# A change to a kernel

A Trainium2 kernel in raw Bass. Each change is traced through the code before it is run; then its result is given, and at the end why.

## The inputs

From the reference program:

~~~python
D_MODEL = 1024
BATCH = 1
SEQ = 1024
DEPTH = 1
CHUNK = 64
Q_BLOCK = 128
MLA_WIDTH = D_MODEL // 2
MLA_V_DIM = 64
MLA_HEADS = MLA_WIDTH // MLA_V_DIM
MLA_QK_NOPE = 64
MLA_QK_ROPE = 32
MLA_Q_RANK = D_MODEL // 4
MLA_KV_RANK = D_MODEL // 8
ROPE_THETA = 10000.0
GDN_WIDTH = D_MODEL // 4
GDN_HEAD_DIM = 64
GDN_HEADS = GDN_WIDTH // GDN_HEAD_DIM
GDN_CONV = 4
POOL_WIDTH = D_MODEL - MLA_WIDTH - GDN_WIDTH
POOL_WINDOWS = (2, 4, 8, 16)
POOL_GROUPS = 4
POOL_GROUP_DIM = POOL_WIDTH // POOL_GROUPS
MIX_WIDTH = MLA_WIDTH + GDN_WIDTH + POOL_WIDTH
IN_SIZES = (MLA_Q_RANK, MLA_KV_RANK, MLA_QK_ROPE, GDN_WIDTH, GDN_WIDTH, GDN_WIDTH, GDN_WIDTH, GDN_HEADS, GDN_HEADS, POOL_WIDTH)
IN_PROJ_DIM = sum(IN_SIZES)
N_GROUPS = 4
EXPERTS_PER_GROUP = 8
N_EXPERTS = N_GROUPS * EXPERTS_PER_GROUP
TOP_K = 2
EXPERT_FF = D_MODEL // 4
MOE_BLOCK = 128
DEEPNORM_ALPHA = (2 * DEPTH) ** 0.25
DEEPNORM_BETA = (8 * DEPTH) ** -0.25
LN_EPS = 1e-5
RMS_EPS = 1e-6
F32 = jnp.float32
def setup_inputs(seed=0):
    out = dict(first_inputs(seed))
    for name, value in second_inputs(seed + 1).items():
        if name != "x":
            out[name + "_2"] = value
    return out
def setup_inputs(seed=0):
    import zlib
    import numpy as np
    out = dict(_drawn_inputs(seed))
    spreads = {}
    factors = {'mla_q_norm': 8.0,
     'mla_kv_norm': 6.065,
     'gdn_out_norm': 3.46,
     'pool_scale': 3.654,
     'router_b_group': 8.0,
     'router_b_expert': 8.0,
     'ffn1_norm_2': 2.93,
     'mix_norm_2': 4.642,
     'na_rpb_2': 8.0,
     'ssm_lam_re_2': 64.0,
     'ssm_lam_im_2': 18.203,
     'ssm_log_dt_2': 18.929,
     'ssm_b_re_2': 35.968,
     'ssm_b_im_2': 37.375,
     'ssm_c_re_2': 35.597,
     'ssm_c_im_2': 35.936,
     'ssm_glu_b_2': 64.0,
     'ffn2_norm_2': 3.345,
     'ple_norm_2': 51.744}
    for name, (base, spread) in spreads.items():
        noise = np.random.default_rng([zlib.crc32(name.encode()), seed]).standard_normal(out[name].shape)
        drawn = base * np.exp(spread * noise) if base else spread * noise
        out[name] = __import__('jax').numpy.asarray(drawn.astype(out[name].dtype))
    for name, factor in factors.items():
        out[name] = (out[name] * factor).astype(out[name].dtype)
    return out
~~~

## The kernel

This version passes the check below. Parts that the changes do not touch are left out, as marked.

~~~python
import math
from contextlib import ExitStack
import concourse.bass as bass
from concourse import mybir
P = 128
F32 = mybir.dt.float32
F32R = mybir.dt.float32r
I32 = mybir.dt.int32
U32 = mybir.dt.uint32
ALU = mybir.AluOpType
ACT = mybir.ActivationFunctionType
AX = mybir.AxisListType.X
SEQ, D = 1024, 1024
TT = SEQ // P
KT = D // P
NW = 512
UPTO = ""
class Steps:
    def __init__(self, eng, sem, at=0):
        self.eng, self.sem, self.at, self.n = eng, sem, at, 0
# ... lines 21 to 29 left out
class Stage:
# ... lines 31 to 38 left out
    def sb(self, name, shape, dt=F32):
        return self.ctx.enter_context(self.nc.sbuf_tensor(f"{self.name}_{name}", shape, dt))
    def both(self, name, shape):
        return in_both_types(self.nc, self.ctx, f"{self.name}_{name}", shape)
    def ps(self, name, shape, dt=F32):
        return self.ctx.enter_context(self.nc.psum_tensor(f"{self.name}_{name}", shape, dt))
    def sem(self, name):
        self.sems.append(self.nc.alloc_semaphore(f"{self.name}_{name}"))
        return self.sems[-1]
def stage_modulation(nc, I, mod):
    CH = 6 * D // NW
    SL = 4
    with Stage(nc, "mod") as s:
# ... lines 52 to 56 left out
        acc = s.ps("acc", [P, SL, NW])
        c_in, b_in, act_c, rep_c, ones_c = (s.sem(x) for x in ("c_in", "b_in", "act_c", "rep_c", "ones_c"))
        w_in = [s.sem(f"w_in{j}") for j in range(SL)]
        w_free, acc_ready, acc_free = s.sem("w_free"), s.sem("acc_ready"), s.sem("acc_free")
# ... lines 61 to 101 left out
def stage_features(nc, name, src, dst, ident, scale=None, bias=None, spread=False):
# ... lines 103 to 152 left out
        acc = s.ps("acc", [P, NW])
# ... lines 154 to 175 left out
GH, GD = 4, 64
# ... lines 177 to 180 left out
def stage_projections(nc, I, hT, ident, kc, lat, zab, gqkv, yT):
    NC = 8
    with Stage(nc, "proj") as s:
# ... lines 184 to 295 left out
        def _(dve):
# ... lines 297 to 301 left out
            for j in range(NC):
# ... lines 303 to 314 left out
                else:
# ... lines 316 to 324 left out
                    bufs = s_bufs
                    cur = cin
                    for n, (r, sh) in enumerate(plan):
# ... lines 328 to 330 left out
                        last = nxt
# ... lines 332 to 396 left out
def stage_delta_rule(nc, gqkv, M, lv, g, beta, gc, egc, kdf, rs, o_tok):
    W = GH * P
    with Stage(nc, "delta") as s:
# ... lines 400 to 408 left out
        S = s.sb("S", [GD, GH, GD])
# ... lines 410 to 500 left out
        def _(dve):
            dve.sem_inc(m["s_sb"], 1)
            dve.sem_inc(m["tile_done"], 1)
            with dve.Fori(0, TT) as i:
# ... lines 505 to 531 left out
                        dve.tensor_tensor(XT[:], bc(M["ident"], full), LT[:, 0], ALU.subtract)
                        dve.tensor_tensor(X[:], bc(M["ident"], full), bank[0][:], ALU.subtract).then_inc(m["x_sb"], 1)
# ... lines 534 to 549 left out
                while st.n < N_DVE:
                    dve.sem_inc(chain, 1)
                    st.n += 1
                dve.wait_ge(m["tile_done"], i + 2)
def stage_delta_out(nc, I, o_tok, zab, yg):
    with Stage(nc, "dout") as s:
# ... lines 556 to 565 left out
        def _(act):
            act.activation(sq[:], o_tok[:], ACT.Square).then_inc(sq_ready, 1)
            act.activation(sz[:], zab[:, :, 0:GW], ACT.Silu).then_inc(silu, 1)
# ... lines 569 to 619 left out
def stage_latent_attention(nc, I, cT, rope, kr, ident, y_tok, y_dram, filler):
    scale = QKD ** -0.5
    with Stage(nc, "mla") as s:
# ... lines 623 to 631 left out
        s_ps, nm_sb, p_sb, pT_ps, pT_a, pT_d, o_ps, y_sb, chain, achain = (s.sem(n) for n in (
            "s_ps", "nm_sb", "p_sb", "pT_ps", "pT_a", "pT_d", "o_ps", "y_sb", "chain", "achain"))
        filled = s.sem("filled")
        tiles = lambda x, w: x[:, :].rearrange("p (t c) -> p t c", t=TT)[:, :, 0:w]
        block = s.ctx.enter_context(nc.Block())
        @block.sync
        def _(sp):
            sp.dma_start(wq[:], I["mla_w_uq"][0].rearrange("(k p) n -> p k n", p=P)).then_inc(w_in, 16)
            sp.dma_start(wkv[:], I["mla_w_ukv"][0]).then_inc(w_in, 16)
            rows = y_dram.rearrange("(b p) d -> p b d", p=P)
            for b in range(0, BLOCKS, 8):
                sp.dma_start(rows[:, b:b + 8], filler.unsqueeze(1).broadcast_to([P, 8, D])).then_inc(filled, 16)
# ... lines 644 to 648 left out
        def _(pe):
            pe.wait_ge(w_in, 32)
            pe.wait_ge(kr_set, 1)
            with pe.Fori(0, HEADS) as h:
                pe.wait_ge(y_sb, h * TT + 1)
# ... lines 654 to 675 left out
                for b in range(TT):
# ... lines 677 to 687 left out
                    if b >= 2:
                        pe.wait_ge(y_sb, h * TT + b)
# ... lines 690 to 694 left out
        def _(act):
            with act.Fori(0, HEADS) as h:
# ... lines 697 to 699 left out
                act.copy(qs[:, :, 0:NOPE], tiles(A[0], NOPE)).then_inc(qk_sb, 1)
# ... lines 701 to 710 left out
        def _(dve):
            dve.sem_inc(y_sb, 1)
            N = 5 + 3 * TT
            with dve.Fori(0, HEADS) as h:
# ... lines 715 to 734 left out
                for b in range(TT):
# ... lines 736 to 745 left out
                    else:
                        dve.sem_inc(pT_d, 1)
                    dve.wait_ge(o_ps, h * TT + b + 1)
                    dve.tensor_scalar(y_tok[:, b, bass.ds(h * VD, VD)], A[3][:, (b % 2) * NW:(b % 2) * NW + VD],
                                      rinv[:, b % 2], None, ALU.mult).then_inc(y_sb, 1)
# ... lines 751 to 753 left out
def stage_mix_out(nc, I, yT, gate, v, nmean, ss):
    with Stage(nc, "mixout") as s:
        w = s.sb("w", [P, KT, D])
        tmp, junk = s.sb("tmp", [P, 2, D]), s.sb("junk", [P, D])
        sm = s.sb("sum", [P, TT])
        acc = s.ps("acc", [P, 2, D])
        w_in, x_in, acc_ready, acc_free, v_ready, sum_ready, mean_ready, chain, sq_done = (s.sem(n) for n in (
# ... lines 761 to 767 left out
        def _(pe):
            pe.wait_ge(w_in, 16)
            for t in range(TT):
                if t >= 2:
                    pe.wait_ge(acc_free, t - 1)
# ... lines 773 to 776 left out
                mm.then_inc(acc_ready, 1)
        @block.vector
        def _(dve):
            dve.wait_ge(x_in, 16)
            for t in range(TT):
                dve.wait_ge(acc_ready, t + 1)
                dve.scalar_tensor_tensor(out=tmp[:, t % 2], in0=gate, scalar=1.0, in1=acc[:, t % 2],
                                         op0=ALU.add, op1=ALU.mult).then_inc(acc_free, 1)
                dve.wait_ge(acc_free, t + 1)
# ... lines 786 to 795 left out
def moments(act, v, v_ready, sm, sum_ready, nmean, mean_ready, junk, chain, ss):
    st = Steps(act, chain)
    for t in range(TT + 1):
        if t < TT:
# ... lines 800 to 806 left out
            act.sem_inc(sum_ready, 1)
# ... lines 808 to 856 left out
FF = 256
BLOCKS = (SEQ * TOPK + NE * (P - 1) + P - 1) // P
# ... lines 859 to 982 left out
            st(dve.tensor_scalar(bef[:, BLOCKS + 1:], pend[0:1, NE - 1:], 1.0 / P, 1.0, ALU.mult, ALU.subtract))
            st(dve.tensor_copy(be[:], bef[:]))
            st(dve.tensor_scalar(be[:, BLOCKS:], be[:, BLOCKS:], 1, None, ALU.logical_shift_right))
def stage_experts(nc, I, M, h_dram, idx_dram, be, y_dram):
    with Stage(nc, "moe") as s:
        idx = s.sb("idx", [P, BLOCKS], I32)
# ... lines 989 to 995 stand in the diff
            "idx_in", "ix_set", "turn_ps", "xT_sb", "gu_ps", "sg_sb", "hh_sb", "th_ps", "hT_sb", "y_ps", "y_sb"))
        gathers = s.sem("gathers")
        gu_in, d_in, x_in, y_out = ([s.sem(f"{n}{j}") for j in range(2)] for n in ("gu_in", "d_in", "x_in", "y_out"))
        block = s.ctx.enter_context(nc.Block())
        pairs = lambda eng: eng.value_load(be[0:1, BLOCKS:BLOCKS + 1], min_val=TT, max_val=BLOCKS // 2)
        last_pair = lambda eng: eng.value_load(be[0:1, BLOCKS + 1:BLOCKS + 2], min_val=TT - 1, max_val=BLOCKS // 2 - 1)
        ident = M["ident"]
        @block.sync
        def _(sp):
            sp.dma_start(idx[:], idx_dram.rearrange("(b p) a -> p (b a)", p=P)).then_inc(idx_in, 16)
            def load_gate_up(b, j):
                e = sp.value_load(be[0:1, bass.ds(b, 1)], min_val=0, max_val=NE - 1)
                sp.wait_ge(gu_ps, b + 1)
                for c, name in enumerate(("moe_w_gate", "moe_w_up")):
                    src = I[name][0][bass.ds(e, 1)].rearrange("a (p k) n -> p (a k) n", p=P)
                    sp.dma_start(wgu[:, j, :, c * FF:(c + 1) * FF], src).then_inc(gu_in[j], 16)
            def load_down(b, j):
                e = sp.value_load(be[0:1, bass.ds(b, 1)], min_val=0, max_val=NE - 1)
                sp.wait_ge(y_ps, b + 1)
                src = I["moe_w_down"][0][bass.ds(e, 1)].rearrange("a (k p) n -> p (a k) n", p=P)
                sp.dma_start(wd[:, j], src).then_inc(d_in[j], 16)
            last = last_pair(sp)
            load_gate_up(0, 0)
            with sp.Fori(0, last) as i:
# ... lines 1020 to 1022 left out
            load_gate_up(last * 2 + 1, 1)
            load_down(last * 2, 0)
            load_down(last * 2 + 1, 1)
        @block.gpsimd
        def _(pool):
            pool.wait_ge(idx_in, 16)
            n = pairs(pool)
            with pool.Fori(0, n) as i:
                for j in range(2):
# ... lines 1032 to 1034 left out
                    pool.sem_inc(gathers, 1)
# ... lines 1036 to 1038 left out
        def _(pe):
            pe.sem_inc(gu_ps, 2)
            pe.sem_inc(y_ps, 2)
            def turn_rows(j, times):
                pe.wait_ge(x_in[j], times * 16 + 16)
                for k in range(KT):
                    mm = pe.transpose(turn[:, k * P:(k + 1) * P], xg[:, j].rearrange("p (q k) -> p k q", k=KT)[:, k], ident)
                mm.then_inc(turn_ps, 1)
            def gate_up(b, j, times):
                pe.wait_ge(gu_in[j], times * 32 + 32)
                pe.wait_ge(xT_sb, b + 3)
# ... lines 1050 to 1065 stand in the diff
                for c in range(2):
                    for k in range(2):
                        mm = pe.matmul(yo[:, c * NW:(c + 1) * NW], hT[:, k], wd[:, j, k, c * NW:(c + 1) * NW], start=(k == 0), stop=(k == 1))
                mm.then_inc(y_ps, 1)
# ... lines 1070 to 1080 stand in the diff
                act.sem_inc(y_out[j], 1)
            act.sem_inc(y_sb, 1)
            act.sem_inc(xT_sb, 2)
# ... lines 1084 to 1095 stand in the diff
                act.wait_ge(y_sb, b * 2 + 3)
# ... lines 1097 to 1122 stand in the diff
        junk, sm = s.sb("junk", [P, D]), s.sb("sum", [P, TT])
        rows = [s.sem("rows0"), s.sem("rows1")]
        chain, v_ready, sum_ready, mean_ready, achain = (s.sem(n) for n in ("chain", "v_ready", "sum_ready", "mean_ready", "achain"))
        block = s.ctx.enter_context(nc.Block())
        @block.gpsimd
        def _(pool):
            for t in range(TT):
                if t >= 2:
                    pool.wait_ge(v_ready, t - 1)
                for c, dst in ((0, a), (1, b)):
                    pool.indirect_dma_start(out=dst[:, t % 2], out_offset=None, in_=y_dram, in_offset=bass.IndirectOffsetOnAxis(
                        ap=dest[:, c * TT + t:c * TT + t + 1], axis=0)).then_inc(rows[t % 2], 16)
        @block.vector
        def _(dve):
            st = Steps(dve, chain)
            for t in range(TT):
                j = t % 2
                dve.wait_ge(rows[j], 32 * (t // 2 + 1))
                st(dve.tensor_scalar(a[:, j], a[:, j], wts[:, t:t + 1], None, ALU.mult))
                st(dve.scalar_tensor_tensor(out=a[:, j], in0=b[:, j], scalar=wts[:, TT + t:TT + t + 1], in1=a[:, j], op0=ALU.mult, op1=ALU.add))
                st(dve.scalar_tensor_tensor(out=a[:, j], in0=gate, scalar=1.0, in1=a[:, j], op0=ALU.add, op1=ALU.mult))
# ... lines 1144 to 1155 left out
def stage_rms_features(nc, name, hT, gain, ones, uT, keep=None):
    with Stage(nc, name) as s:
# ... lines 1158 to 1160 left out
        acc = s.ps("acc", [P, SEQ])
# ... lines 1162 to 1165 left out
        def _(sp):
            sp.dma_start(g[:], gain.rearrange("(k p) -> p k", p=P)).then_inc(gin, 16)
            if keep is not None:
                sp.dma_start(keep, hT[:]).then_inc(kept, 16)
                sp.wait_ge(kept, 16)
        @block.scalar
        def _(act):
            for k in range(KT):
                if k >= 2:
                    act.wait_ge(sq_used, k - 1)
                act.activation(sq[:, k % 2], hT[:, k], ACT.Square).then_inc(sq_ready, 1)
# ... lines 1177 to 1186 left out
        def _(dve):
# ... lines 1188 to 1193 left out
            for k in range(KT):
                dve.scalar_tensor_tensor(out=uT[:, k], in0=hT[:, k], scalar=g[:, k:k + 1], in1=r[:],
                                         op0=ALU.mult, op1=ALU.mult).then_inc(done, 1)
def stage_linear(nc, name, groups, tiles, act_part, dve_part, steps=0, bufs=2, scratch=None):
    kt = sum(src.shape[1] for g in groups for _, src in g)
    n = len(groups)
    with Stage(nc, name) as s:
        w = s.sb("w", [P, 2, kt, P])
        tmp = s.sb("tmp", scratch) if scratch else None
        acc = s.ps("acc", [P, bufs, n, SEQ])
        w_in = [s.sem("w_in0"), s.sem("w_in1")]
        acc_ready, acc_free, act_ready, chain = (s.sem(x) for x in ("acc_ready", "acc_free", "act_ready", "chain"))
        per = sum(len(g) for g in groups)
        block = s.ctx.enter_context(nc.Block())
        @block.sync
        def _(sp):
            with sp.Fori(0, tiles // 2) as i:
                for j in range(2):
                    sp.wait_ge(acc_ready, i * 2 + j + 1)
                    k0 = 0
                    for g in groups:
# ... lines 1215 to 1219 left out
        def _(pe):
            pe.sem_inc(acc_ready, 2)
            with pe.Fori(0, tiles // 2) as i:
                for j in range(2):
                    b = j % bufs
                    pe.wait_ge(acc_free, i * 2 + j + 2)
                    pe.wait_ge(w_in[j], i * (16 * per) + 16 * per)
                    k0 = 0
                    for q, g in enumerate(groups):
# ... lines 1229 to 1237 left out
                    mm.then_inc(acc_ready, 1)
        @block.scalar
        def _(act):
            if act_part is not None:
                with act.Fori(0, tiles // 2) as i:
                    for j in range(2):
                        act.wait_ge(acc_ready, i * 2 + j + 3)
                        act.wait_ge(acc_free, i * 2 + j + bufs)
                        act_part(act, i * 2 + j, j, [acc[:, j % bufs, q] for q in range(n)], tmp).then_inc(act_ready, 1)
        @block.vector
        def _(dve):
            dve.sem_inc(acc_free, bufs + 1)
            with dve.Fori(0, tiles // 2) as i:
                for j in range(2):
                    st = Steps(dve, chain, at=(i * 2 + j) * steps)
                    dve.wait_ge(acc_ready, i * 2 + j + 3)
                    if act_part is not None:
                        dve.wait_ge(act_ready, i * 2 + j + 1)
                    dve_part(dve, i * 2 + j, j, [acc[:, j % bufs, q] for q in range(n)], tmp, st).then_inc(acc_free, 1)
                    assert st.n == steps
def tile_of(x, m):
    return x[:, bass.ds(m, 1), :].rearrange("p a t -> p (a t)")
def stage_split(nc, name, src, high, low):
    kt = src.shape[1]
    with Stage(nc, name) as s:
# ... lines 1263 to 1270 left out
                eng.wait_ge(up, k + 1)
                eng.tensor_tensor(low[:, k], src[:, k], high[:, k], ALU.subtract).then_inc(done, 1)
        @block.vector
        def _(dve):
            rest(dve, 0, low_a)
# ... lines 1276 to 1282 stand in the diff
    n = len(groups)
    with Stage(nc, name) as s:
        (w, wl), wh = s.both("w", [P, 2, kt, P]), s.sb("w_high", [P, 2, kh, P], F32R)
        tmp = s.sb("tmp", scratch) if scratch else None
        acc = s.ps("acc", [P, bufs, n, SEQ])
# ... lines 1288 to 1294 stand in the diff
        def _(sp):
            with sp.Fori(0, tiles // 2) as i:
                for j in range(2):
                    sp.wait_ge(acc_ready, i * 2 + j + 1)
                    k0 = 0
                    for g in groups:
# ... lines 1301 to 1305 left out
        def _(pool):
            with pool.Fori(0, tiles // 2) as i:
                for j in range(2):
                    pool.wait_ge(w_in[j], i * (16 * per) + 16 * per)
                    pool.sem_inc(begun, 1)
                    pool.tensor_copy(wh[:, j], w[:, j, 0:kh]).then_inc(w_high, 1)
                    pool.wait_ge(w_high, i * 2 + j + 1)
                    pool.tensor_tensor(wl[:, j, 0:kh], w[:, j, 0:kh], wh[:, j], ALU.subtract).then_inc(w_ready, 1)
        @block.tensor
        def _(pe):
            pe.sem_inc(acc_ready, 2)
# ... lines 1317 to 1326 stand in the diff
                                if not low:
                                    for c in range(2):
                                        cols = slice(c * NW, (c + 1) * NW)
                                        mm = pe.matmul(acc[:, b, q, cols], w[:, j, k], high[:, kk, cols], start=(k == k0), stop=(k == k0 + kg - 1))
                                    k += 1
                                    continue
# ... lines 1333 to 1337 left out
                                    cols = slice(c * NW, (c + 1) * NW)
                                    mm = pe.matmul(acc[:, b, q, cols], wl[:, j, k], high[:, kk, cols],
                                                   start=False, stop=(k == k0 + kg - 1))
                                k += 1
                        k0 += kg
                    mm.then_inc(acc_ready, 1)
# ... lines 1344 to 1352 stand in the diff
        def _(dve):
            dve.sem_inc(acc_free, bufs + 1)
            with dve.Fori(0, tiles // 2) as i:
                for j in range(2):
# ... lines 1357 to 1363 stand in the diff
    rows = lambda x: x.rearrange("(k p) n -> p k n", p=P)
    stage_split(nc, name + "_split", uT, uh, low)
    def silu_gate(act, m, j, acc, tmp):
        return act.activation(tile_of(aT, m), acc[0], ACT.Silu)
    def times_up(dve, m, j, acc, tmp, st):
        return dve.tensor_tensor(tile_of(aT, m), tile_of(aT, m), acc[1], ALU.mult)
    stage_split_linear(nc, name + "_in", [[(rows(wg), uh, low)], [(rows(wu), uh, low)]], FT, silu_gate, times_up)
    UN = FT // 2
    with Stage(nc, name + "_out") as s:
        (w, wl), wh = s.both("w", [P, 2, 2, NW]), s.sb("w_high", [P, 2, 2, NW], F32R)
        acc = s.ps("acc", [P, 4, SEQ])
        w_in = [s.sem("w_in0"), s.sem("w_in1")]
        w_high, w_ready, a_high, a_ready, used, acc_free, h_in = (s.sem(x) for x in (
            "w_high", "w_ready", "a_high", "a_ready", "used", "acc_free", "h_in"))
        begun = s.sem("begun")
        block = s.ctx.enter_context(nc.Block())
        down = rows(wd)
# ... lines 1381 to 1383 left out
        def units(eng, c, unit):
            unit(0, c * UN, c * UN // 2, c, True)
            with eng.Fori(0, UN // 2) as i:
# ... lines 1387 to 1396 left out
        def _(pool):
            pool.dma_start(hT[:], h_keep).then_inc(h_in, 16)
            for c in range(2):
                def halve(u, n, turn, j, first):
                    pool.wait_ge(w_in[j], turn * 16 + 16)
                    pool.sem_inc(begun, 1)
# ... lines 1403 to 1414 left out
        def _(dve):
# ... lines 1416 to 1418 left out
            def leave(c):
                dve.wait_ge(used, UN * (c + 1) + 2)
                dve.wait_ge(h_in, 16)
                for q in range(4):
                    k = 4 * c + q
                    dve.scalar_tensor_tensor(out=hT[:, k], in0=acc[:, q], scalar=0.5, in1=hT[:, k],
                                             op0=ALU.mult, op1=ALU.add).then_inc(acc_free, 1)
# ... lines 1426 to 1430 left out
        def _(pe):
            pe.sem_inc(used, 2)
            for c in range(2):
                def products(u, n, turn, j, first):
                    pe.wait_ge(w_ready, n + 1)
                    pe.wait_ge(a_ready, n + 1)
                    for q in range(4):
                        if c and first:
                            pe.wait_ge(acc_free, q + 1)
# ... lines 1440 to 1490 left out
GRID = 64
NAH, NAW = 8, 16
HD = 64
PAIRS = SEQ // (2 * GRID)
PADR = 128
EDGE, INNER = 14, 9
SLOTS = EDGE + INNER
def pair_window(p):
    rows = SEQ // GRID
    clip = lambda r: min(max(r - NAH // 2, 0), rows - NAH)
# ... lines 1501 to 1504 left out
def stage_neighbourhood(nc, I, K, ident, uT, naT, shift_dram):
    R = 2 * NAH - 1
    scale = HD ** -0.5
    U = PAIRS * 2
    with Stage(nc, "na") as s:
# ... lines 1510 to 1517 left out
        S = [s.ps("S0", [P, SEQ]), s.ps("S1", [P, SEQ])]
# ... lines 1519 to 1527 left out
        def _(sp):
            sp.dma_start(mask[:], K["na_mask"]).then_inc(m["mask_in"], 16)
            sp.wait_ge(m["zeroed"], 1)
            with sp.Fori(0, 4) as i:
# ... lines 1532 to 1534 left out
                sp.wait_ge(m["y_sb"], i * U + 1)
                for hh in range(2):
                    for r, dr, n, at in ((0, 1, EDGE, 0), (64, 0, EDGE, 0), (0, 3, NAH, EDGE), (64, 3, NAH, EDGE + 1)):
                        sp.dma_start(tb[r:r + GRID, hh, at:at + n], shifted(i, hh, dr, n)).then_inc(m["b_in"], 16)
# ... lines 1539 to 1542 left out
        def window(u):
            p, hh = u // 2, u % 2
# ... lines 1545 to 1547 left out
        def _(pe):
            pe.sem_inc(m["w_used"], 1)
            with pe.Fori(0, 4) as i:
# ... lines 1551 to 1562 left out
                pe.sem_inc(m["w_used"], 1)
# ... lines 1564 to 1566 left out
                def scores(u):
                    p, hh, row, n, slot = window(u)
# ... lines 1569 to 1575 left out
                def turn_out(p):
                    pe.wait_ge(m["y_sb"], i * U + 2 * p + 3)
# ... lines 1578 to 1581 left out
                for u in range(U):
                    p, hh, row, n, slot = window(u)
# ... lines 1584 to 1600 left out
                    if u >= 2:
                        pe.wait_ge(m["y_sb"], i * U + u)
# ... lines 1603 to 1611 left out
        def _(act):
            with act.Fori(0, 4) as i:
# ... lines 1614 to 1616 left out
                for u in range(U):
                    p, hh, row, n, slot = window(u)
# ... lines 1619 to 1624 left out
        def _(dve):
            dve.sem_inc(m["yT_sb"], 1)
            dve.sem_inc(m["y_sb"], 1)
            N = 1 + 2 * U - U + U
            dve.wait_ge(m["mask_in"], 16)
            with dve.Fori(0, 4) as i:
# ... lines 1631 to 1638 left out
                def largest(u):
                    p, hh, row, n, slot = window(u)
# ... lines 1641 to 1643 left out
                    dve.sem_inc(m["units"], 1)
# ... lines 1645 to 1651 left out
                for u in range(U):
                    p, hh, row, n, slot = window(u)
# ... lines 1654 to 1660 left out
                    else:
                        dve.sem_inc(m["pT_d"], 1)
# ... lines 1663 to 1666 left out
                    dve.tensor_scalar(yt[:, p % 2, hh * HD:(hh + 1) * HD], O[:, u % 2, 0:HD], rinv[:, u % 2], None,
                                      ALU.mult).then_inc(m["y_sb"], 1)
                dve.wait_ge(m["yT_ps"], i * PAIRS + PAIRS)
                dve.tensor_copy(naT[:, bass.ds(i, 1), (PAIRS - 1) * P:].rearrange("p a t -> p (a t)"), T[:, 768:768 + P]).then_inc(m["yT_sb"], 1)
                while st.n < N:
                    dve.sem_inc(m["chain"], 1)
                    st.n += 1
SG, SP_, SI = 32, 64, 16
# ... lines 1675 to 1688 left out
def stage_ssm_parameters(nc, I, ident, powers, w8, r8, bbar, ct):
    ND = 2 * GP
    W = lambda n: I[n + "_2"][0]
    with Stage(nc, "ssmpar") as s:
        rows = s.sb("rows", [3 * ND, 2, SP_])
# ... lines 1694 to 1704 left out
        def _(sp):
            for n, name in enumerate(("ssm_lam_re", "ssm_lam_im")):
                sp.dma_start(rows[n * ND:(n + 1) * ND], W(name).rearrange("d (q g) p -> (d q) g p", g=2)).then_inc(par, 16)
            sp.dma_start(ldt[2 * ND:], W("ssm_log_dt").rearrange("d (q g) -> (d q) g", g=2)).then_inc(par, 16)
# ... lines 1709 to 1720 left out
        def _(pe):
            pe.wait_ge(par, NPAR)
            pe.wait_ge(exp_rows, 1)
            pe.matmul(ps[:, 0:3 * ND], rows[:, :, :].rearrange("a g p -> a (g p)"), ident[0:3 * ND, 0:3 * ND], start=True, stop=True).then_inc(turned, 1)
# ... lines 1725 to 1737 left out
        def _(dve):
# ... lines 1739 to 1743 left out
            dve.tensor_copy(rows[2 * ND:], ldt[2 * ND:].unsqueeze(2).broadcast_to([ND, 2, SP_])).then_inc(exp_rows, 1)
# ... lines 1745 to 1815 left out
def stage_phasors(nc, w8, wt):
    with Stage(nc, "phasors") as s:
        ND = 2 * GP
# ... lines 1819 to 1837 left out
def stage_ssm(nc, I, M, uT, powers, r8, bbar, ct, wt, yT, shift_dram):
    ident, flip = M["ident"], M["flip"]
    W = lambda n: I[n + "_2"][0]
    G8 = 2 * PQ
    with Stage(nc, "ssm") as s:
# ... lines 1843 to 1853 left out
        R = s.sb("R", [P, PQ, NCH])
        z = s.sb("z", [P, 2, PQ, NCH])
        rows = s.sb("bias_rows", [8 * (2 * NAH - 1), PADR])
# ... lines 1857 to 1865 left out
        def _(sp):
            sp.sem_inc(m["t_in"], 1)
            for j in range(L):
                sp.dma_start(dcol[j * SI:(j + 1) * SI], W("ssm_d").rearrange("(g i) -> i g", i=SI)).then_inc(m["d_in"], 16)
# ... lines 1870 to 1883 left out
        def _(pool):
# ... lines 1885 to 1888 left out
            pool.memset(rows[:], 0.0).then_inc(m["rows_set"], 1)
            pool.wait_ge(m["rows_set"], 1)
            lo = GRID - NAW
            pool.dma_start(rows[:, lo:lo + 2 * NAW - 1], I["na_rpb_2"][0].rearrange("h r c -> (h r) c")).then_inc(m["rows_in"], 16)
            pool.wait_ge(m["rows_in"], 16)
            with pool.Fori(0, GRID) as i:
                pool.dma_start(shift_dram[bass.ds(GRID - 1 - i, 1)].rearrange("c r k -> (c r) k"),
                               rows[:, bass.ds(i, GRID)]).then_inc(m["shifted"], 16)
            pool.wait_ge(m["shifted"], 16 * GRID)
        @block.tensor
        def _(pe):
            pe.sem_inc(m["s2_ps"], 1)
            pe.wait_ge(m["zeroed"], 1)
            with pe.Fori(0, Q) as i:
# ... lines 1903 to 1915 left out
                for d in range(2):
# ... lines 1917 to 1952 left out
                    else:
                        mm.then_inc(m["y_ps"], 1)
# ... lines 1955 to 1960 left out
                mm.then_inc(m["y_ps"], 1)
# ... lines 1962 to 1966 left out
        def _(act):
            act.sem_inc(m["q_done"], 1)
            with act.Fori(0, Q) as i:
# ... lines 1970 to 1984 left out
                act.wait_ge(m["y_ps"], i * 2 + 2)
# ... lines 1986 to 1992 left out
        def _(dve):
# ... lines 1994 to 1996 left out
            with dve.Fori(0, Q) as i:
                st = Steps(dve, m["chain"], at=i * N)
                op = lambda o, a, b, f: st(dve.tensor_tensor(o, a, b, f))
                for d in range(2):
# ... lines 2001 to 2026 left out
                    if d:
                        dve.wait_ge(m["y_ps"], i * 2 + 1)
# ... lines 2029 to 2059 left out
                    dve.sem_inc(m["pad_sb"], 1)
                dve.wait_ge(m["t_in"], i * (32 * L) + 32 * L + 1)
                dve.wait_ge(m["y_ps"], i * 2 + 1)
# ... lines 2063 to 2070 left out
                dve.sem_inc(m["chain"], N - st.n)
def stage_glu(nc, I, yT, oT):
    rows = lambda x: x.rearrange("(k p) n -> p k n", p=P)
    with ExitStack() as a:
        bcol = a.enter_context(nc.sbuf_tensor("glu_b", [P, 4], F32))
        stage_load(nc, "glub", [(bcol[:], I["ssm_glu_b_2"][0].rearrange("(k p) -> p k", p=P))])
        def gate(act, m, j, acc, tmp):
            return act.activation(tmp[:, j], acc[0], ACT.Sigmoid, bias=bcol[:, bass.ds(m, 1)])
        def times(dve, m, j, acc, tmp, st):
            return dve.tensor_tensor(tile_of(oT, m), tile_of(yT, m), tmp[:, j], ALU.mult)
        stage_linear(nc, "glu", [[(rows(I["ssm_glu_w_2"][0]), yT)]], 4, gate, times, scratch=[P, 2, SEQ])
def stage_copy(nc, name, pairs):
    stage_load(nc, name, pairs)
def stage_mixer(nc, I, K, M, hT, hh, uT, ul, h_keep):
    ident, ones = M["ident"], M["ones"]
    W = lambda n: I[n + "_2"][0]
    rows = lambda x: x.rearrange("(k p) n -> p k n", p=P)
    ND = 2 * GP
    shift_dram = nc.dram_tensor("bias_shifted", [GRID, 8 * (2 * NAH - 1), GRID], F32, kind="Internal").ap()
    with ExitStack() as a:
        ssmT = a.enter_context(nc.sbuf_tensor("ssmT", [P, 4, SEQ], F32))
        stage_rms_features(nc, "rms2", hT, W("mix_norm"), ones, uT, keep=h_keep)
        if UPTO[1:] != "nax":
            with ExitStack() as b:
                def bb(name, shape):
                    return b.enter_context(nc.sbuf_tensor(name, shape, F32))
                yS = bb("yS", [P, 4, SEQ])
                with ExitStack() as c:
                    def cb(name, shape):
                        return c.enter_context(nc.sbuf_tensor(name, shape, F32))
                    powers, w8, r8 = cb("powers", [P, 2, L + 1, ND]), cb("w8", [P, 2, ND]), cb("r8", [P, ND])
                    bbar, ct = cb("bbar", [P, 2, ND, SI]), cb("ct", [P, 2, ND, SI])
                    wt = hT[:, :, :].rearrange("p k t -> p (k t)").rearrange("p (c n t) -> p c n t", c=2, t=NCH)
# ... lines 2104 to 2106 left out
                stage_glu(nc, I, yS, ssmT)
            if UPTO.endswith("s5"):
                return dump(nc, {"s5": ssmT})
        naT = a.enter_context(nc.sbuf_tensor("naT", [P, 4, SEQ], F32))
        stage_neighbourhood(nc, I, K, ident, uT, naT, shift_dram)
        if UPTO.endswith("na"):
            return dump(nc, {"na": naT})
# ... lines 2114 to 2128 stand in the diff
        stage_split(nc, "splitm", mT, ul, ml)
        stage_split_linear(nc, "mixout2", [[(rows(W("w_out")), ul, ml)]], KT, None, add)
def shape_constants():
    import numpy as np
    j, i = np.meshgrid(np.arange(P), np.arange(P), indexing="ij")
    same = j // 64 == i // 64
# ... lines 2135 to 2166 left out
def first_block(nc, I, K, M, sq, v, yT):
    with ExitStack() as ctx, nc.allow_non_contiguous_dma(reason="short columns of parameters"):
        def sb(name, shape, dt=F32):
            return ctx.enter_context(nc.sbuf_tensor(name, shape, dt))
        y_dram = nc.dram_tensor("y_rows", [BLOCKS * P, D], F32, kind="Internal").ap()
        ident = M["ident"]
# ... lines 2173 to 2175 left out
        with ExitStack() as first:
            def fb(name, shape, dt=F32):
                return first.enter_context(nc.sbuf_tensor(name, shape, dt))
# ... lines 2179 to 2181 left out
            hT = v
            with ExitStack() as b:
                x = b.enter_context(nc.sbuf_tensor("x", [P, TT, D], F32))
                stage_load(nc, "x", [(x[:], I["x"][0].rearrange("(t p) d -> p t d", p=P))])
                stage_features(nc, "h", x, hT, ident, scale=mcol[:, KT:], bias=mcol[:, 0:KT])
            stage_projections(nc, I, hT, ident, K, lat, zab, gqkv, yT)
            if UPTO == "proj":
                return dump(nc, {"lat": lat, "zab": zab, "gqkv": gqkv, "pool": yT[:, 6:8]})
            with ExitStack() as a:
              if UPTO != "mla":
                def ab(name, shape):
                    return a.enter_context(nc.sbuf_tensor(name, shape, F32))
# ... lines 2194 to 2201 left out
            with ExitStack() as a:
                def ab(name, shape):
                    return a.enter_context(nc.sbuf_tensor(name, shape, F32))
# ... lines 2205 to 2234 left out
def second_block(nc, I, K, M, hT, hh, out):
    ident, ones = M["ident"], M["ones"]
    W = lambda n: I[n + "_2"][0]
    with ExitStack() as a:
        def ab(name, shape, dt=F32):
            return a.enter_context(nc.sbuf_tensor(name, shape, dt))
        uT, ul = in_both_types(nc, a, "uT", [P, KT, SEQ])
        h_keep = nc.dram_tensor("h_keep", [P, KT, SEQ], F32, kind="Internal").ap()
        with ExitStack() as b:
            aT = b.enter_context(nc.sbuf_tensor("aT", [P, FT, SEQ], F32))
            if UPTO[1:] not in ("na", "s5", "h4"):
                stage_rms_features(nc, "rms1", hT, W("ffn1_norm"), ones, uT, keep=h_keep)
                stage_ffn(nc, "ffn1", W("ffn1_w_gate"), W("ffn1_w_up"), W("ffn1_w_down"), uT, ul, aT, hT, hh, h_keep)
        if UPTO.endswith("h3"):
            return dump(nc, {"h": hT})
        stage_mixer(nc, I, K, M, hT, hh, uT, ul, h_keep)
        if UPTO.endswith("h4"):
            return dump(nc, {"h": hT})
        with ExitStack() as b:
            aT = b.enter_context(nc.sbuf_tensor("aT2", [P, FT, SEQ], F32))
            stage_rms_features(nc, "rms3", hT, W("ffn2_norm"), ones, uT, keep=h_keep)
            stage_ffn(nc, "ffn2", W("ffn2_w_gate"), W("ffn2_w_up"), W("ffn2_w_down"), uT, ul, aT, hT, hh, h_keep)
        with ExitStack() as b:
# ... lines 2258 to 2261 left out
            stage_rms_features(nc, "rms4", hT, W("ple_norm"), ones, uT)
            rows = lambda x: x.rearrange("(k p) n -> p k n", p=P)
            def gate(act, m, j, acc, tmp):
                return act.activation(tmp[:, j], acc[0], ACT.Sigmoid)
            def add(dve, m, j, acc, tmp, st):
                st(dve.tensor_tensor(tmp[:, j], tmp[:, j], acc[1], ALU.mult))
                return dve.tensor_tensor(tile_of(hT, m), tile_of(hT, m), tmp[:, j], ALU.add)
            uh = b.enter_context(nc.sbuf_tensor("uh", [P, KT, SEQ], F32R))
            stage_split(nc, "split4", uT, uh, ul)
            stage_split_linear(nc, "ple", [[(rows(W("ple_w_gate")), uh, ul)], [(rows(W("ple_w_proj")), pT)]], KT, gate, add,
                         steps=1, scratch=[P, 2, SEQ])
        stage_rms_features(nc, "rms5", hT, I["final_norm_2"], ones, uT)
        stage_store(nc, uT, ident, out)
def build(nc, I, K, sq_at, out):
    with ExitStack() as ctx, nc.allow_non_contiguous_dma(reason="short columns of parameters"):
# ... lines 2277 to 2279 left out
        hT, hh = in_both_types(nc, ctx, "hT", [P, KT, SEQ])
# ... lines 2281 to 2320 left out
~~~

## The check

Each version is built for the chip and then run in the instruction-level simulator with its race detector on. The run must end, and the outputs must be finite and agree with the reference within bounds. A version can fail by a data race, a semaphore race, a deadlock, NaN or inf, wrong values, a read of memory that it has not written, or a refusal by the build. The simulator fills memory that was never written with NaN and refuses most reads of bytes that still belong to an earlier tile.

## Change 1, to the kernel above

~~~diff
--- before.py
+++ after.py
@@ -989,7 +989,7 @@
         one_idx = s.sb("one_idx", [P, 2], I32)
         xg, xT = s.sb("xg", [P, 2, D]), s.sb("xT", [P, 2, KT, P])
         wgu, wd = s.sb("w_gate_up", [P, 2, KT, 2 * FF]), s.sb("w_down", [P, 2, 2, D])
-        sg, hh, hT = s.sb("sg", [P, FF]), s.sb("hh", [P, FF]), s.sb("hT", [P, 2, P])
+        sg, hh, hT = s.sb("sg", [P, 2, FF]), s.sb("hh", [P, 2, FF]), s.sb("hT", [P, 2, P])
         y = s.sb("y", [P, 2, D])
         turn, gu, th, yo = s.ps("turn", [P, D]), s.ps("gu", [P, 2, NW]), s.ps("th", [P, NW]), s.ps("yo", [P, D])
         idx_in, ix_set, turn_ps, xT_sb, gu_ps, sg_sb, hh_sb, th_ps, hT_sb, y_ps, y_sb = (s.sem(n) for n in (
@@ -1050,16 +1050,16 @@
                 for k in range(KT):
                     mm = pe.matmul(gu[:, j], xT[:, j, k], wgu[:, j, k], start=(k == 0), stop=(k == KT - 1))
                 mm.then_inc(gu_ps, 1)
-            def step(i, j, ahead=True):
+            def step(i, j, ahead=2):
                 b, after = i * 2 + j, i + j
                 if ahead:
-                    turn_rows(1 - j, after)
+                    gate_up(b + 1, 1 - j, after)
                 pe.wait_ge(hh_sb, b + 1)
                 for k in range(2):
-                    mm = pe.transpose(th[:, k * P:(k + 1) * P], hh[:, k * P:(k + 1) * P], ident)
+                    mm = pe.transpose(th[:, k * P:(k + 1) * P], hh[:, j, k * P:(k + 1) * P], ident)
                 mm.then_inc(th_ps, 1)
-                if ahead:
-                    gate_up(b + 1, 1 - j, after)
+                if ahead == 2:
+                    turn_rows(j, i + 1)
                 pe.wait_ge(d_in[j], i * 16 + 16)
                 pe.wait_ge(hT_sb, b + 1)
                 pe.wait_ge(y_sb, b * 2 + 1)
@@ -1070,11 +1070,12 @@
             last = last_pair(pe)
             turn_rows(0, 0)
             gate_up(0, 0, 0)
+            turn_rows(1, 0)
             with pe.Fori(0, last) as i:
                 step(i, 0)
                 step(i, 1)
-            step(last, 0)
-            step(last, 1, ahead=False)
+            step(last, 0, ahead=1)
+            step(last, 1, ahead=0)
         @block.scalar
         def _(act):
             for j in range(2):
@@ -1084,12 +1085,15 @@
             def take_rows(b, j):
                 act.wait_ge(turn_ps, b + 1)
                 act.copy(xT[:, j, :, :].rearrange("p k c -> p (k c)"), turn[:]).then_inc(xT_sb, 1)
-            def step(i, j, ahead=True):
+            def gate(b, j):
+                act.wait_ge(gu_ps, b + 3)
+                act.activation(sg[:, j], gu[:, j, 0:FF], ACT.Silu).then_inc(sg_sb, 1)
+            def step(i, j, ahead=2):
                 b = i * 2 + j
-                act.wait_ge(gu_ps, b + 3)
-                act.activation(sg[:], gu[:, j, 0:FF], ACT.Silu).then_inc(sg_sb, 1)
                 if ahead:
-                    take_rows(b + 1, 1 - j)
+                    gate(b + 1, 1 - j)
+                if ahead == 2:
+                    take_rows(b + 2, j)
                 act.wait_ge(y_ps, b + 3)
                 act.wait_ge(y_out[j], i * 16 + 1)
                 act.copy(y[:, j, 0:NW], yo[:, 0:NW]).then_inc(y_sb, 1)
@@ -1097,26 +1101,37 @@
                 act.dma_start(y_dram[bass.ds(b * P, P)], y[:, j]).then_inc(y_out[j], 16)
             last = last_pair(act)
             take_rows(0, 0)
+            gate(0, 0)
+            take_rows(1, 1)
             with act.Fori(0, last) as i:
                 step(i, 0)
                 step(i, 1)
-            step(last, 0)
-            step(last, 1, ahead=False)
+            step(last, 0, ahead=1)
+            step(last, 1, ahead=0)
             for j in range(2):
                 act.wait_ge(y_out[j], last * 16 + 17)
                 act.sem_inc(gathers, 1)
         @block.vector
         def _(dve):
-            n = pairs(dve)
-            with dve.Fori(0, n) as i:
-                for j in range(2):
-                    dve.wait_ge(sg_sb, i * 2 + j + 1)
-                    dve.tensor_tensor(hh[:], sg[:], gu[:, j, FF:], ALU.mult).then_inc(hh_sb, 1)
-                    dve.wait_ge(th_ps, i * 2 + j + 1)
-                    dve.tensor_copy(hT[:, :, :].rearrange("p k c -> p (k c)"), th[:, 0:2 * P]).then_inc(hT_sb, 1)
-                    dve.wait_ge(y_ps, i * 2 + j + 3)
-                    dve.wait_ge(y_out[j], i * 16 + 1)
-                    dve.tensor_copy(y[:, j, NW:], yo[:, NW:]).then_inc(y_sb, 1)
+            def times_up(b, j):
+                dve.wait_ge(sg_sb, b + 1)
+                dve.tensor_tensor(hh[:, j], sg[:, j], gu[:, j, FF:], ALU.mult).then_inc(hh_sb, 1)
+            def step(i, j, ahead=True):
+                b = i * 2 + j
+                dve.wait_ge(th_ps, b + 1)
+                dve.tensor_copy(hT[:, :, :].rearrange("p k c -> p (k c)"), th[:, 0:2 * P]).then_inc(hT_sb, 1)
+                if ahead:
+                    times_up(b + 1, 1 - j)
+                dve.wait_ge(y_ps, b + 3)
+                dve.wait_ge(y_out[j], i * 16 + 1)
+                dve.tensor_copy(y[:, j, NW:], yo[:, NW:]).then_inc(y_sb, 1)
+            last = last_pair(dve)
+            times_up(0, 0)
+            with dve.Fori(0, last) as i:
+                step(i, 0)
+                step(i, 1)
+            step(last, 0)
+            step(last, 1, ahead=False)
 def stage_combine(nc, y_dram, dest, wts, gate, v, nmean, ss):
     with Stage(nc, "combine") as s:
         a, b = s.sb("a", [P, 2, D]), s.sb("b", [P, 2, D])
@@ -1276,7 +1291,7 @@
         @block.gpsimd
         def _(pool):
             rest(pool, 1, low_b)
-def stage_split_linear(nc, name, groups, tiles, act_part, dve_part, steps=0, bufs=2, scratch=None):
+def stage_split_linear(nc, name, groups, tiles, act_part, dve_part, steps=0, bufs=2, scratch=None, early=0):
     terms = [t for g in groups for t in g]
     kt = sum(t[1].shape[1] for t in terms)
     kh = sum(t[1].shape[1] for t in terms if len(t) == 3)
@@ -1288,7 +1303,7 @@
         w_in = [s.sem("w_in0"), s.sem("w_in1")]
         w_high, w_ready, acc_ready, acc_free, act_ready, chain = (s.sem(x) for x in (
             "w_high", "w_ready", "acc_ready", "acc_free", "act_ready", "chain"))
-        begun = s.sem("begun")
+        begun, early_ready = s.sem("begun"), s.sem("early_ready")
         per = sum(len(g) for g in groups)
         block = s.ctx.enter_context(nc.Block())
         @block.sync
@@ -1317,10 +1332,16 @@
             with pe.Fori(0, tiles // 2) as i:
                 for j in range(2):
                     b = j % bufs
-                    pe.wait_ge(acc_free, i * 2 + j + 2)
+                    if early:
+                        pe.wait_ge(act_ready, i * 2 + j + 1)
+                    else:
+                        pe.wait_ge(acc_free, i * 2 + j + 2)
                     pe.wait_ge(w_ready, i * 2 + j + 1)
                     k0 = 0
                     for q, g in enumerate(groups):
+                        if early and q == early:
+                            mm.then_inc(early_ready, 1)
+                            pe.wait_ge(acc_free, i * 2 + j + 2)
                         kg, k = sum(t[1].shape[1] for t in g), k0
                         for _, high, *low in g:
                             for kk in range(high.shape[1]):
@@ -1344,9 +1365,13 @@
         @block.scalar
         def _(act):
             if act_part is not None:
+                act.sem_inc(act_ready, 1)
                 with act.Fori(0, tiles // 2) as i:
                     for j in range(2):
-                        act.wait_ge(acc_ready, i * 2 + j + 3)
+                        if early:
+                            act.wait_ge(early_ready, i * 2 + j + 1)
+                        else:
+                            act.wait_ge(acc_ready, i * 2 + j + 3)
                         act.wait_ge(acc_free, i * 2 + j + bufs)
                         act_part(act, i * 2 + j, j, [acc[:, j % bufs, q] for q in range(n)], tmp).then_inc(act_ready, 1)
         @block.vector
@@ -1357,7 +1382,7 @@
                     st = Steps(dve, chain, at=(i * 2 + j) * steps)
                     dve.wait_ge(acc_ready, i * 2 + j + 3)
                     if act_part is not None:
-                        dve.wait_ge(act_ready, i * 2 + j + 1)
+                        dve.wait_ge(act_ready, i * 2 + j + 2)
                     dve_part(dve, i * 2 + j, j, [acc[:, j % bufs, q] for q in range(n)], tmp, st).then_inc(acc_free, 1)
                     assert st.n == steps
 def stage_ffn(nc, name, wg, wu, wd, uT, low, aT, hT, uh, h_keep):
@@ -2114,15 +2139,15 @@
         mT, ml = in_both_types(nc, a, "mT", [P, KT, SEQ])
         stage_split(nc, "split2", uT, hh, ul)
         def gates(act, m, j, acc, tmp):
-            act.activation(tmp[:, 0], acc[0], ACT.Sigmoid)
-            return act.activation(tmp[:, 1], acc[1], ACT.Sigmoid)
+            act.activation(tmp[:, j, 0], acc[0], ACT.Sigmoid)
+            return act.activation(tmp[:, j, 1], acc[1], ACT.Sigmoid)
         def blend(dve, m, j, acc, tmp, st):
-            st(dve.tensor_tensor(tmp[:, 0], tmp[:, 0], acc[2], ALU.mult))
-            st(dve.tensor_tensor(tmp[:, 1], tmp[:, 1], acc[3], ALU.mult))
-            return dve.tensor_tensor(tile_of(mT, m), tmp[:, 0], tmp[:, 1], ALU.add)
+            st(dve.tensor_tensor(tmp[:, j, 0], tmp[:, j, 0], acc[2], ALU.mult))
+            st(dve.tensor_tensor(tmp[:, j, 1], tmp[:, j, 1], acc[3], ALU.mult))
+            return dve.tensor_tensor(tile_of(mT, m), tmp[:, j, 0], tmp[:, j, 1], ALU.add)
         wi = rows(W("w_in"))
         stage_split_linear(nc, "blend", [[(wi[:, :, 2048:3072], hh, ul)], [(wi[:, :, 3072:4096], hh, ul)], [(rows(W("w_attn_out")), naT)],
-                                   [(rows(W("w_ssm_out")), ssmT)]], KT, gates, blend, steps=2, bufs=1, scratch=[P, 2, SEQ])
+                                   [(rows(W("w_ssm_out")), ssmT)]], KT, gates, blend, steps=2, bufs=1, scratch=[P, 2, 2, SEQ], early=2)
         def add(dve, m, j, acc, tmp, st):
             return dve.tensor_tensor(tile_of(hT, m), tile_of(hT, m), acc[0], ALU.add)
         stage_copy(nc, "hback", [(hT[:], h_keep)])
~~~

### Trace

1. The diff, hunk by hunk.
- `stage_experts` SBUF: `sg` and `hh` become `[P, 2, FF]`.
- PE `step`: `gate_up(b + 1, …)` moves ahead of the `hh_sb` wait. `turn_rows` for block b+2 follows the `th` transposes, with a prologue `turn_rows(1, 0)`.
- ACT: new `gate`. `step` does `gate(b + 1)` and `take_rows(b + 2)` before the `yo` copy.
- DVE: `times_up(b + 1)` runs inside step b, and the trip count becomes `last_pair` plus a tail.
- `stage_split_linear`: an `early` argument, semaphore `early_ready`, `act_ready` seeded with 1, the DVE wait raised to +2, and the PE wait split.
- `blend`: scratch `[P, 2, 2, SEQ]`, `tmp[:, j, …]`, `early=2`.

2. Block coverage in the experts. PE turns 0 and 1 in the prologue. Step b turns b+2, so the loop, whose last b is 2·last−1, reaches 2·last+1. Gate-up is 0 in the prologue and b+1 per step, and `step(last, 0, ahead=1)` gives 2·last+1. ACT uses the same pattern. DVE does `times_up(0)`, then b+1, ending at 2·last+1 in `step(last, 0)`. All agree.
The semaphore arguments: block b+1 in slot 1−j uses `after = i + j`. For b=0 this is slot 1, wait 32. For b=1 it is slot 0, wait 64, the second load of that slot. `turn_rows(j, i + 1)` waits `x_in[j] >= 32` for block 2. Correct.

3. Is `turn` overwritten before ACT copies it? `turn_rows(1, 0)` follows `gate_up(0,…)`, which waits `xT_sb >= 3`: seed 2 plus `take_rows(0)`. In step b, `gate_up(b + 1)` waits `xT_sb >= b + 4`, so `take_rows(b+1)` is complete before turn b+2. Closed, and the two `turn` banks have no simultaneous reader and writer.

4. Is `xT[:, j]` overwritten by `take_rows(b + 2, j)` while gate-up b reads it? ACT first passes `act.wait_ge(gu_ps, b + 4)` inside `gate(b + 1)`. With seed 2 that means gate-ups 0..b+1 are complete. The prologue's `take_rows(1, 1)` touches a slot never used. Closed.

5. Is `gu[:, 1 - j]` rewritten early? Gate-up b+1 now runs before the `hh_sb >= b+1` wait. Its bank was last used by block b−1, whose DVE read is `times_up(b-1)`. PE waited `hh_sb >= b` in step b−1, and that is exactly this multiply. It in turn waited `sg_sb >= b`, so ACT's read is also over. At b=0 bank 1 is fresh. At b=7 the prior wait is 7, completing multiplies 0..6, and bank 0 held block 6. Each `gu[:, j]` is 512 fp32, one whole bank, so DVE or ACT reading block b's bank does not collide with PE writing the other.

6. `sg[:, 1-j]`: `gate(b+1)` waits gate-up b+1, which PE issued after `hh_sb >= b`, so `times_up(b-1)` has read it. `hh[:, 1-j]`: `times_up(b+1)` comes after DVE's `th_ps >= b + 1`, so transposes 0..b are done, and block b−1 in that slot with them. Without two slots `gate(b+1)` could overwrite `sg` before `times_up(b)`; the new dimension prevents it.

7. `th`, `hT`, `yo`, `y`. PE writes `th` for b after its own step b−1 `hT_sb >= b` wait, so DVE's copy b−1 is over. DVE writes `hT` for b after its step b−1 wait `y_ps >= b + 2`, which is down product b−1 complete (seed 2). PE writes `yo` after `y_sb >= 2b+1`: seed 1 plus two copies per earlier block. `y[:, j]` waits `y_out[j] >= i*16+1`: seed 1 plus i stores. Closed.

8. Does the new order form a cycle? First trip: PE turns 0; ACT takes 0; PE does gate-up 0 and turn 1; ACT gates 0 (`gu_ps` 3) and takes 1 (`turn_ps` 2). PE step 0: `xT_sb >= 4` is met by take 1, so gate-up 1 runs; `hh_sb >= 1` comes from `times_up(0)`; then transposes and turn 2. ACT step 0: gate 1 needs `gu_ps >= 4`, take 2 needs `turn_ps >= 3`, and both are issued before PE's down wait. DVE: `hT`, then `times_up(1)` needs gate 1, which precedes ACT's `y_ps` wait.
Middle trip b=6: PE needs take 7, done by ACT in step 5 from PE's step 5 turn, ahead of down 5. No back edge.
SP: `load_gate_up(b+1)` waits `gu_ps >= b+2`, gate-up b−1 complete, which PE passed in step b−2. `load_down(b)` waits down b−2. The SP loop body and the pool's waits before each gather are left out; neither is judged. The tail calls on SP wait only for work earlier than their consumers.

9. `last_pair(dve)` reads `be[0:1, BLOCKS+1:…]`, written with the other words before this stage, and PE and ACT already used the same lambda. DVE's count of 2·last+2 blocks matches PE's.

10. `stage_split_linear`, callers with `early=0`. ACT seeds `act_ready` with 1, DVE waits m+2 (m = i*2+j): seed plus m+1 parts, so part m is done. PE keeps its `acc_free` wait. With `act_part` None there is no seed and no `act_ready` wait. The counts hold.

11. `blend`, `bufs=1`, four groups of `[P, SEQ]`: group q fills banks 2q and 2q+1. PE at m waits `act_ready >= m + 1`, meaning ACT parts 0..m−1. It then writes banks 0–3. Who else reads those? `blend` on DVE reads only `acc[2]` and `acc[3]`; `gates` reads `acc[0]` and `acc[1]`. The increment sits on the second activation; the Trainium skill's PSUM page says ScalarE's queue is strict FIFO, so the first activation went through before it. Banks 4–7 are written only after `pe.wait_ge(acc_free, m + 2)`: seed 2 plus DVE parts 0..m−1. `start` flags clear bits per bank, so groups in separate bank pairs do not disturb each other.

12. Is `early_ready` on the right matmul? At q == 2, `mm` is the last one issued for group 1, and the TensorE page states that matmuls complete in program order, so `early_ready >= m+1` means both gate groups are finished. ACT reads banks 0–3 while PE writes 4–7: no shared bank.

13. `tmp[:, j]`: ACT at m waits `acc_free >= m + bufs` = m+1, which is DVE parts 0..m−2. Slot j was last read by part m−2, and part m−1 uses the other slot. At m=2 the wait is 3, so part 0 is done. At m=7 it is 8, so parts 0..5 are done, and slot 1 was part 5's. The bound is exact. Had `tmp` stayed single, part m−1 would still be using it.

14. Cycle in `blend`? m=0: PE waits 1, seeded. ACT gets `early_ready` 1 and `acc_free` 1. PE passes `acc_free >= 2`, seeded. DVE gets `acc_ready` 3 and `act_ready` 2, then `acc_free` 3. m=1: PE needs `act_ready` 2, then `acc_free` 3. The last, m=7, needs 8 and 9; both come. No cycle.

15. Space in `blend`: `tmp` grows from 8 to 16 KiB. With each `in_both_types` pair as one buffer (`hback` restoring `hT` after `hh` was used supports this), live: hT 32, uT 32, ssmT 16, naT 16, mT 32, w 24, w_high 16, tmp 16 = 184 KiB, plus constants whose declarations are left out. The SBUF page gives about 208 usable, so roughly 24 remain. PSUM stays at 8 banks. In the experts `sg` and `hh` add 2 KiB together.

16. No fault was found. The riskiest access is ACT's early write into `tmp[:, j]` and PE's early write into banks 0–3 while DVE is still on the previous tile; `act.wait_ge(acc_free, i * 2 + j + bufs)` and `pe.wait_ge(act_ready, i * 2 + j + 1)` close them. Residual doubt lies with the unseen gather waits and constant sizes. The forecast is a pass.

Verdict before the run: it passes the check (chance of passing: 89 in 100).

### Result

The version passed the check.

## Why change 1 passed

A near version failed with a data race:

~~~text
RaceCondition: Single-core race (core 0)
WRITE(blend_tmp) without proper synchronization with prior op READ(blend_tmp) which is DVE instruction #2674, but this WRITE is only synchronized with DVE instructions through #2671.
Prior Instruction I-9599 : DVE TensorTensor out=[dt.float32@mT_set:R[DVE_tmp_9604][[8192, 128], [1, 1024]]] in=[dt.float32@blend_tmp_set:[[2048, 128], [1, 1024]], dt.float32@blend_tmp_set+1024:[[2048, 128], [1, 1024]]] op=AluOpType.add  update:S[blend_acc_free]++1
[cut]
~~~

From that version to this one:

~~~diff
--- before.py
+++ after.py
@@ -2140,13 +2140,13 @@
         stage_split(nc, "split2", uT, hh, ul)
         def gates(act, m, j, acc, tmp):
-            act.activation(tmp[:, 0], acc[0], ACT.Sigmoid)
-            return act.activation(tmp[:, 1], acc[1], ACT.Sigmoid)
+            act.activation(tmp[:, j, 0], acc[0], ACT.Sigmoid)
+            return act.activation(tmp[:, j, 1], acc[1], ACT.Sigmoid)
         def blend(dve, m, j, acc, tmp, st):
-            st(dve.tensor_tensor(tmp[:, 0], tmp[:, 0], acc[2], ALU.mult))
-            st(dve.tensor_tensor(tmp[:, 1], tmp[:, 1], acc[3], ALU.mult))
-            return dve.tensor_tensor(tile_of(mT, m), tmp[:, 0], tmp[:, 1], ALU.add)
+            st(dve.tensor_tensor(tmp[:, j, 0], tmp[:, j, 0], acc[2], ALU.mult))
+            st(dve.tensor_tensor(tmp[:, j, 1], tmp[:, j, 1], acc[3], ALU.mult))
+            return dve.tensor_tensor(tile_of(mT, m), tmp[:, j, 0], tmp[:, j, 1], ALU.add)
         wi = rows(W("w_in"))
         stage_split_linear(nc, "blend", [[(wi[:, :, 2048:3072], hh, ul)], [(wi[:, :, 3072:4096], hh, ul)], [(rows(W("w_attn_out")), naT)],
-                                   [(rows(W("w_ssm_out")), ssmT)]], KT, gates, blend, steps=2, bufs=1, scratch=[P, 2, SEQ], early=2)
+                                   [(rows(W("w_ssm_out")), ssmT)]], KT, gates, blend, steps=2, bufs=1, scratch=[P, 2, 2, SEQ], early=2)
         def add(dve, m, j, acc, tmp, st):
             return dve.tensor_tensor(tile_of(hT, m), tile_of(hT, m), acc[0], ALU.add)
~~~

The most fragile place is the scratch of `blend`. With `early=2`, ACT starts tile m on `early_ready`, before the whole product is finished, and `act.wait_ge(acc_free, i * 2 + j + bufs)` holds it behind DVE. With `bufs=1` that is m+1. `dve.sem_inc(acc_free, bufs + 1)` seeds 2, so the wait covers DVE parts 0..m-2 and leaves part m-1 free to run. The old `act.wait_ge(acc_ready, i * 2 + j + 3)` covered it: PE's whole product m came after `acc_free >= m + 2`, which is part m-1 done.

The near version kept `scratch=[P, 2, SEQ]` and `tmp[:, 0]`. Its message shows this gap: the WRITE, which by the code is ACT's (the printed part does not name its engine), is ordered through DVE #2671, while the read is #2674. Each tile has three DVE instructions (two multiplies and the add), so #2671 is likely the previous tile's add. The named reader is the `add` of `blend_tmp` and `blend_tmp+1024`.

With `tmp[:, j, …]` and `[P, 2, 2, SEQ]`, tile m meets only part m-2 in its slot, which the wait covers. The deciding rule, that every reader of the overwritten bytes lies inside the waited count, comes from the code's counts and the message.

The trace in hindsight. The forecast was right. Step 13 decided it: its count, parts 0..m-2, and its remark that with a single `tmp` "part m−1 would still be using it" match the near version's message. Steps 5, 11 and 12 close the `gu` banks and the early bank writes with correct counts.

Step 15 rests on unprinted constants and an inferred aliasing of the pairs; the build accepted the space. Step 8 left the SP loop and the gather waits open; the run ended without deadlock or race report. Step 11 takes the first activation's completion from ScalarE's strict FIFO, while the increment sits on the second; the simulator accepts this, and the chip was not run.

To carry over. When an engine's start wait is moved to an earlier signal, recount which readers of its scratch the old wait covered through other engines, and check that the remaining wait reaches the last reader of each slot.
